# A change to a kernel

A Trainium2 kernel in Tile for eight cores. Each change is traced through the code before it is run; then its result is given, and at the end why.

## The inputs

From the reference program:

~~~python
D_MODEL = 1024
BATCH = 1
SEQ = 256
DEPTH = 1
DEC_BATCH = 1
DEC_SEQ = 1024
PAST_LEN = 128
SSD_WIDTH = D_MODEL
SSD_HEADDIM = 64
SSD_HEADS = SSD_WIDTH // SSD_HEADDIM
SSD_GROUPS = 2
SSD_HPG = SSD_HEADS // SSD_GROUPS
SSD_STATE = 128
SSD_CHUNK = 128
CONV_K = 5
CONV_CH = SSD_WIDTH + 2 * SSD_GROUPS * SSD_STATE
GLA_HEADS = 4
GLA_KEY = D_MODEL // 2
GLA_VAL = D_MODEL
GLA_DK = GLA_KEY // GLA_HEADS
GLA_DV = GLA_VAL // GLA_HEADS
GLA_LOWRANK = 16
GLA_GATE_NORM = 16.0
GLA_CHUNK = 64
MIX_WIDTH = SSD_WIDTH + GLA_VAL
IN_SIZES = (SSD_WIDTH, SSD_WIDTH, SSD_GROUPS * SSD_STATE, SSD_GROUPS * SSD_STATE, SSD_HEADS, SSD_HEADS,
            GLA_KEY, GLA_KEY, GLA_VAL, GLA_VAL, GLA_LOWRANK)
IN_PROJ = sum(IN_SIZES)
MEM_TOKENS = 256
MEM_HEADS = 4
MEM_HD = D_MODEL // MEM_HEADS
D_FF = 4 * D_MODEL
ALPHA = (2 * DEPTH) ** 0.25
BETA = (8 * DEPTH) ** -0.25
LN_EPS = 1e-5
RMS_EPS = 1e-5
kernel_name = "hybrid_ssd_gla_memory_encoder"
_first_inputs = setup_float32
~~~

The reference program's inputs, by name, type and shape, before any split over the cores:

~~~text
x_prompt: bfloat16 [1, 256, 1024]
x_sample: bfloat16 [1, 1024, 1024]
mem_prompt: bfloat16 [1, 256, 1024]
mem_sample: bfloat16 [1, 256, 1024]
w_in: bfloat16 [1, 1024, 5680]
conv_w: bfloat16 [1, 5, 1536]
conv_b: bfloat16 [1, 1536]
a_log_f: bfloat16 [1, 16]
a_log_b: bfloat16 [1, 16]
dt_bias_f: bfloat16 [1, 16]
dt_bias_b: bfloat16 [1, 16]
d_skip: bfloat16 [1, 16]
ssd_norm_g: bfloat16 [1, 1024]
w_gk_f: bfloat16 [1, 16, 512]
b_gk_f: bfloat16 [1, 512]
w_gk_b: bfloat16 [1, 16, 512]
b_gk_b: bfloat16 [1, 512]
gla_norm_g: bfloat16 [1, 256]
w_out: bfloat16 [1, 2048, 1024]
ln1_g: bfloat16 [1, 1024]
ln1_b: bfloat16 [1, 1024]
w_mq: bfloat16 [1, 1024, 1024]
w_mk: bfloat16 [1, 1024, 1024]
w_mv: bfloat16 [1, 1024, 1024]
w_mo: bfloat16 [1, 1024, 1024]
ln2_g: bfloat16 [1, 1024]
ln2_b: bfloat16 [1, 1024]
w_ff1: bfloat16 [1, 1024, 4096]
w_ff2: bfloat16 [1, 4096, 1024]
ln3_g: bfloat16 [1, 1024]
ln3_b: bfloat16 [1, 1024]
~~~

## The kernel

This version passes the check below. Parts that the changes do not touch are left out, as marked.

~~~python
import numpy as np
import ml_dtypes
from concourse import mybir
import concourse.bass as bass
BF = mybir.dt.bfloat16
F32 = mybir.dt.float32
AF = mybir.ActivationFunctionType
OP = mybir.AluOpType
PSUM = bass.MemoryType.PSUM
RG = [list(range(8))]
ALPHA = 2.0 ** 0.25
T = 1280
NCH = 10
NPART = 2
def input_shard_spec():
    return {}
def _consts():
    j = np.arange(128)[:, None].astype(np.float64)
    s = np.arange(128)[None, :].astype(np.float64)
    one = np.ones((128, 1))
    jc = j
    le = (j <= s) * 1.0
# ... lines 23 to 38 left out
def kernel(tc, ins, outs):
    nc = tc.nc
    P = {k: (v[0] if len(v.shape) > 0 else v) for k, v in ins.items()}
# ... lines 42 to 45 left out
    vpid = nc.vector.partition_id()
    gpid = nc.gpsimd.partition_id()
    apid = nc.scalar.partition_id()
    tpid = nc.tensor.partition_id()
    sS, pS, grpS = spid % 2, spid // 2, spid // 4
    sV, pV = vpid % 2, vpid // 2
    sG, pG = gpid % 2, gpid // 2
    sA = apid % 2
    def ds(start, n):
        return bass.ds(start, n)
    import contextlib
    es = contextlib.ExitStack()
    with es:
        keep = es.enter_context(tc.tile_pool(name="keep", bufs=1))
        wring = es.enter_context(tc.tile_pool(name="wring", bufs=4))
        cst = keep.tile([128, cpack.shape[1]], BF, name="cst")
        def C(n):
            o, w = coff[n]
            return cst[:, o:o + w]
        ident = C("ident")
        sendo = keep.tile([128, 4, 2, 2, 160], BF, name="sendo")
        sendy = keep.tile([128, 4, 2, 2, 160], BF, name="sendy")
        recvo = keep.tile([128, 8, 2, 160], BF, name="recvo")
        xres = keep.tile([128, 8, 160], BF, name="xres")
        eps = keep.tile([128, 1], F32, name="eps")
        nc.vector.memset(eps[:], 1e-5)
        prm = keep.tile([128, 56], F32, name="prm")
        R_LN = {1: (0, 8), 2: (16, 24), 3: (32, 40)}
        R_SSDG = 48
        np_, ns_ = 32 // NPART, 128 // NPART
        PT = np_ + ns_
        mixes = contextlib.ExitStack()
        with mixes:
            mx = mixes.enter_context(tc.tile_pool(name="mx", bufs=1))
            wk = mixes.enter_context(tc.tile_pool(name="wk", bufs=2))
            wcp = mixes.enter_context(tc.tile_pool(name="wcp", bufs=4))
            pmm = mixes.enter_context(tc.tile_pool(name="pmm", bufs=3, space=PSUM))
            ptp = mixes.enter_context(tc.tile_pool(name="ptp", bufs=2, space=PSUM))
            psm = mixes.enter_context(tc.tile_pool(name="psm", bufs=3, space=PSUM))
            wr = win.rearrange("(k p) n -> p k n", p=128)
            perm = keep.tile([128, 128], BF, name="perm")
            permd = nc.inline_tensor(np.concatenate([np.eye(128), np.eye(128)[::-1]], 0).astype(ml_dtypes.bfloat16), name="permd")
            NCK = 5
            xn = mx.tile([128, NCK, 1024], BF, name="xn", tag="xn")
            def load_x(c):
                if c == 0:
                    src = P["x_prompt"][ds(sS * 128, 128), :]
                else:
                    src = P["x_sample"][ds((c - 1) * 128 + sS * (7 - 2 * (c - 1)) * 128, 128), :]
                nc.sync.dma_start(out=xn[:, c, :], in_=src)
            nc.sync.dma_start(out=perm[:], in_=permd[ds(sS * 128, 128), :])
            load_x(0)
            w_t = mx.tile([128, 8, 304], BF, name="w_t", tag="wth")
            nc.sync.dma_start(out=w_t[:, :, 0:256], in_=wr[:, :, ds(3616 + pS * 256, 256)])
            nc.scalar.dma_start(out=w_t[:, :, 256:288], in_=wr[:, :, 2560:2592])
            nc.scalar.dma_start(out=w_t[:, :, 288:304], in_=wr[:, :, 5664:5680])
# ... lines 102 to 106 left out
            xh = mx.tile([4, 1024], BF, name="xh", tag="xh")
            for i in range(2):
                nc.sync.dma_start(out=xh[i:i + 1, :], in_=P["x_prompt"][ds(128 + i - sS * (1 + 2 * i), 1), :])
                nc.sync.dma_start(out=xh[2 + i:3 + i, :], in_=P["x_sample"][ds(512 + i - sS * (1 + 2 * i), 1), :])
            wc = {}
            def load_c(names, cols):
                t = wcp.tile([128, 8, 256], BF, name="wcs")
                o = 0
                for (st, n) in cols:
                    nc.sync.dma_start(out=t[:, :, o:o + n], in_=wr[:, :, ds(st, n)])
                    o += n
                for i, n in enumerate(names):
                    wc[n] = t[:, :, 128 * i:128 * i + 128]
            load_c(("k0", "q0"), ((3104 + pS * 128, 128), (2592 + pS * 128, 128)))
            wgk = mx.tile([17, 256], BF, name="wgk")
            dtb = mx.tile([128, 32], BF, name="dtb")
            alog = mx.tile([128, 32], BF, name="alog")
            fbw = mx.tile([17, 2, 128], BF, name="fbw")
            for d, (w, b) in enumerate((("w_gk_f", "b_gk_f"), ("w_gk_b", "b_gk_b"))):
                nc.gpsimd.dma_start(out=fbw[0:16, d, :], in_=P[w][:, ds(pG * 128, 128)])
                nc.gpsimd.dma_start(out=fbw[16:17, d, :], in_=P[b][ds(pG * 128, 128)].unsqueeze(0))
            for d, (b, a) in enumerate((("dt_bias_f", "a_log_f"), ("dt_bias_b", "a_log_b"))):
                nc.gpsimd.dma_start(out=dtb[:, 16 * d:16 * d + 16], in_=P[b].partition_broadcast(128))
                nc.gpsimd.dma_start(out=alog[:, 16 * d:16 * d + 16], in_=P[a].partition_broadcast(128))
            prow = mx.tile([26, 128], BF, name="prow")
            cwo = [pG * 256, pG * 256 + 128, 1024 + (gpid // 4) * 128, 1280 + (gpid // 4) * 128]
            for i in range(4):
                nc.gpsimd.dma_start(out=prow[5 * i:5 * i + 5, :], in_=P["conv_w"][:, ds(cwo[i], 128)])
            nc.gpsimd.dma_start(out=prow[20:22, :], in_=P["conv_b"][ds(cwo[0], 256)].rearrange("(a b) -> a b", b=128))
            for i in range(2, 4):
                nc.gpsimd.dma_start(out=prow[20 + i:21 + i, :], in_=P["conv_b"][ds(cwo[i], 128)].unsqueeze(0))
            nc.gpsimd.dma_start(out=prow[24:26, :], in_=P["gla_norm_g"].rearrange("(a b) -> a b", b=128))
            dsk = mx.tile([128, 16], BF, name="dsk")
            nc.gpsimd.dma_start(out=dsk[:], in_=P["d_skip"].partition_broadcast(128))
            prow2 = mx.tile([56, 128], BF, name="prow2")
            for i, n in enumerate(["ln1_g", "ln1_b", "ln2_g", "ln2_b", "ln3_g", "ln3_b", "ssd_norm_g"]):
                nc.gpsimd.dma_start(out=prow2[8 * i:8 * i + 8, :], in_=P[n].rearrange("(a b) -> a b", b=128))
            load_c(("x0", "x1"), ((1024 + pS * 256, 256),))
            load_c(("B0", "C0"), ((2048 + grpS * 128, 128), (2304 + grpS * 128, 128)))
# ... lines 146 to 148 left out
            def load_w(key, src, eng):
                t = wring.tile([128, 8, 1024], BF, name="wt")
                for q4 in range(4):
                    eng.dma_start(out=t[:, 2 * q4:2 * q4 + 2, :], in_=src[:, 2 * q4:2 * q4 + 2, :])
                ring[key] = t
            wo = P["w_out"].rearrange("(k p) n -> p k n", p=128)
            xrt = wring.tile([128, 8, 1024], BF, name="wt")
            xrecvG = xrt[:, 0:4, :].rearrange("p a (b f) -> p (a b) f", b=2)
            xrecvS = xrt[:, 4:8, :].rearrange("p a (b f) -> p (a b) f", b=2)
            load_w("wo0", wo[:, 0:8, :], nc.sync)
            load_w("wo1", wo[:, 8:16, :], nc.sync)
            load_w("mq", P["w_mq"].rearrange("(k p) n -> p k n", p=128), nc.sync)
            mn = []
            for m in range(2):
                t = wcp.tile([128, 2, 1024], BF, name="wcs")
                nc.sync.dma_start(out=t[:], in_=P["mem_prompt" if m == 0 else "mem_sample"].rearrange("(a p) n -> p a n", p=128))
                mn += [t[:, 0, :], t[:, 1, :]]
            XW = 648
            xT = keep.tile([128, 8, XW], BF, name="xT", tag="xT")
            nc.gpsimd.memset(sendo[:], 0.0)
            nc.gpsimd.memset(sendy[:], 0.0)
            nc.vector.memset(xT[:, :, 0:2], 0.0)
            nc.vector.memset(xT[:, :, 132:134], 0.0)
            v = mx.tile([128, NCK, 256], BF, name="v")
            dtr = mx.tile([128, NCK, 32], F32, name="dtr")
            lrT = mx.tile([32, NCK * 128], BF, name="lrT")
            nc.vector.memset(lrT[:], 1.0)
            sp = mx.tile([128, NCK, 256], BF, name="sp", tag="sp")
            def cs(c):
                return slice(c * 128, (c + 1) * 128)
            def xs_(c):
                o = 2 if c == 0 else 134 + (c - 1) * 128
                return slice(o, o + 128)
            def front_tp(c):
                tp = ptp.tile([128, 8, 128], BF, name="tp")
                for k in range(8):
                    nc.tensor.transpose(tp[:, k, :], xn[:, c, k * 128:(k + 1) * 128], perm[:])
                nc.vector.tensor_copy(xT[:, 0:5, xs_(c)], tp[:, 0:5, :])
                nc.scalar.copy(xT[:, 5:8, xs_(c)], tp[:, 5:8, :])
            def front_mm(c):
                pt = pmm.tile([128, 304], F32, name="mm")
                for k in range(8):
                    nc.tensor.matmul(pt[:], xT[:, k, xs_(c)], w_t[:, k, :], start=(k == 0), stop=(k == 7))
                lrt = wk.tile([128, 16], BF, name="lrt")
                nc.vector.tensor_copy(lrt[:], pt[:, 288:304])
                nc.vector.tensor_copy(dtr[:, c, :], pt[:, 256:288])
                nc.scalar.copy(v[:, c, :], pt[:, 0:256])
                return lrt
            def front_lr(c, lrt):
                tp2 = ptp.tile([128, 8, 128], BF, name="tp")
                nc.tensor.transpose(tp2[0:16, 0, :], lrt[:], ident)
                return nc.vector.tensor_copy(lrT[0:16, cs(c)], tp2[0:16, 0, :])
            with tc.manual_schedule(engines={mybir.EngineType.PE, mybir.EngineType.DVE, mybir.EngineType.Activation}):
                front_tp(0)
                front_tp(1)
                prev = None
                for c in range(NCK):
                    lrt = front_mm(c)
                    if c + 2 < NCK:
                        front_tp(c + 2)
                    if prev is not None:
                        front_lr(*prev)
                    prev = (c, lrt)
                lastf = front_lr(*prev)
            tp = ptp.tile([128, 8, 128], BF, name="tp")
# ... lines 214 to 217 left out
            XR = [(2, 0, 128), (134, 128, 512)]
            def proj(name, evac):
                for (x0, t0, n) in XR:
                    pm = pmm.tile([128, 512], F32, name="mm")
                    for k in range(8):
                        nc.tensor.matmul(pm[:, 0:n], wc[name][:, k, :], xT[:, k, x0:x0 + n], start=(k == 0), stop=(k == 7))
                    evac(pm[:, 0:n], t0, n)
            qT = mx.tile([128, 640], BF, name="qT", tag="qT")
            kT = mx.tile([128, 640], BF, name="kT", tag="kT")
            proj("k0", lambda ps, t0, n: nc.vector.tensor_copy(kT[:, t0:t0 + n], ps))
            proj("q0", lambda ps, t0, n: nc.vector.tensor_scalar(out=qT[:, t0:t0 + n], in0=ps, scalar1=128.0 ** -0.5, scalar2=None, op0=OP.mult))
            tp = ptp.tile([128, 8, 128], BF, name="tp")
            nc.tensor.transpose(tp[:, 0, 0:26], prow[:], ident[0:26, 0:26])
            cwb = mx.tile([128, 26], F32, name="cwb")
            nc.vector.tensor_copy(cwb[:], tp[:, 0, 0:26])
            cwf = mx.tile([128, 4, 5], F32, name="cwf")
            for k in range(5):
                nc.vector.tensor_copy(cwf[:, :, k:k + 1], cwb[:, 0:20].rearrange("p (i k) -> p i k", k=5)[:, :, ds(k + sV * (4 - 2 * k), 1)])
            dg = mx.tile([128, 20, 128], BF, name="dg", tag="dg")
# ... lines 237 to 240 left out
            dskf = mx.tile([128, 2], F32, name="dskf")
            for h2 in range(2):
                nc.vector.tensor_copy(dskf[64 * h2:64 * h2 + 64, :], dsk[64 * h2:64 * h2 + 64, :].rearrange("p (q t h) -> p q t h", t=2, h=2)[:, ds(pV, 1), :, h2:h2 + 1].rearrange("p q t h -> p (q t h)"))
            diagD = mx.tile([128, 2, 128], BF, name="diagD")
# ... lines 245 to 249 left out
            for c in range(NCK):
                pg = psm.tile([128, 256], F32, name="sm")
                nc.tensor.matmul(pg[:], lrT[0:17, cs(c)], wgk[:], start=True, stop=True)
                nc.scalar.activation(sp[:, c, :], pg[:], AF.Softplus, scale=-1.0)
            dts = mx.tile([128, NCK, 32], F32, name="dts")
            nc.vector.tensor_tensor(out=dtr[:], in0=dtr[:], in1=dtb[:].unsqueeze(1).broadcast_to((128, NCK, 32)), op=OP.add)
            lsp = nc.scalar.activation(dts[:], dtr[:], AF.Softplus)
            aneg = mx.tile([128, 32], F32, name="aneg")
            with tc.issue_after(lsp.ins):
                nc.scalar.activation(aneg[:], alog[:], AF.Exp)
            dt8 = mx.tile([128, NCK, 8], F32, name="dt8")
            an8 = mx.tile([128, 8], F32, name="an8")
# ... lines 262 to 265 left out
            a8 = mx.tile([128, NCK, 8], F32, name="a8")
            nc.vector.scalar_tensor_tensor(out=a8[:], in0=dt8[:], scalar=-1.0, in1=an8[:].unsqueeze(1).broadcast_to((128, NCK, 8)), op0=OP.mult, op1=OP.mult)
            a8b = mx.tile([128, 8, NCK], BF, name="a8b")
# ... lines 269 to 274 left out
            pd = psm.tile([128, 2, 8, NCK], F32, name="sm")
            nc.tensor.matmul(pd[:, 0, 0:4, :].rearrange("p d c -> p (d c)"), C("gt"), aA, start=True, stop=True)
            nc.tensor.matmul(pd[:, 0, 4:8, :].rearrange("p d c -> p (d c)"), C("lt"), aB, start=True, stop=True)
            nc.tensor.matmul(pd[:, 1].rearrange("p d c -> p (d c)"), C("ones"), a8b[:].rearrange("p d c -> p (d c)"), start=True, stop=True)
            dec = mx.tile([128, 2, 8, NCK], F32, name="dec")
            nc.scalar.activation(dec[:], pd[:], AF.Exp)
            Eall = mx.tile([128, NCK, 4, 128], BF, name="Eall")
            Call = mx.tile([128, 8, 4, 128], BF, name="Call")
            for c in range(NCK):
                am = wk.tile([128, 8, 128], BF, name="am")
                for i8 in range(8):
                    eng = nc.gpsimd if i8 % 3 == 2 else nc.vector
                    eng.tensor_scalar(out=am[:, i8, :], in0=C("gt") if i8 < 4 else C("lt"), scalar1=a8[:, c, i8:i8 + 1], scalar2=1.0, op0=OP.mult, op1=OP.mult)
                pe = psm.tile([128, 4, 128], F32, name="sm")
                for h in range(4):
                    nc.tensor.matmul(pe[:, h, :], am[:, h, :], C("le"), start=True, stop=False)
                    nc.tensor.matmul(pe[:, h, :], am[:, 4 + h, :], C("ge"), start=False, stop=True)
                nc.scalar.activation(Eall[:, c], pe[:], AF.Exp)
                for d in range(2):
                    if d == 0 and c <= 1:
                        continue
                    pa = psm.tile([128, 4, 128], F32, name="sm")
                    for h in range(4):
                        nc.tensor.matmul(pa[:, h, :], a8b[:, 4 * d + h, c:c + 1].broadcast_to((128, 128)), C("le") if d == 0 else C("ge"), start=True, stop=True)
                    nc.scalar.activation(Call[:, c if d else 3 + c], pa[:], AF.Exp)
            qt = mx.tile([128, NCK, 2, 128], BF, name="qt")
            kt = mx.tile([128, NCK, 2, 128], BF, name="kt")
            gsc = mx.tile([128, NCK, 4], F32, name="gsc")
            ktok = mx.tile([128, NCK, 2, 128], BF, name="ktok")
            for c in range(NCK):
                pS_ = psm.tile([128, 2, 130], F32, name="sm")
                nc.tensor.matmul(pS_[:, 0, :], sp[:, c, 0:128], C("lec"), start=True, stop=True)
                nc.tensor.matmul(pS_[:, 1, :], sp[:, c, 128:256], C("gec"), start=True, stop=True)
                eq = wk.tile([128, 2, 128], BF, name="eq")
                ek = wk.tile([128, 2, 128], BF, name="ek")
# ... lines 310 to 314 left out
                tp = ptp.tile([128, 8, 128], BF, name="tp")
# ... lines 316 to 318 left out
            hp = mx.tile([128, 8, 256], BF, name="hp")
            gsx = mx.tile([128, NCK, 2], F32, name="gsx")
            nc.vector.tensor_tensor(out=gsx[:, 0:4, 0], in0=gsc[:, 0:4, 1], in1=gsc[:, 1:5, 0], op=OP.mult)
            nc.vector.tensor_tensor(out=gsx[:, 1:5, 1], in0=gsc[:, 1:5, 3], in1=gsc[:, 0:4, 2], op=OP.mult)
            xsG = mx.tile([128, 512], BF, name="xsG")
            xsS = mx.tile([128, 512], BF, name="xsS")
            xrG = mx.tile([128, 512], BF, name="xrG", tag="xh")
            xrS = mx.tile([128, 512], BF, name="xrS")
            def exchange(dst, src):
                with tc.collective(replica_groups=RG, shared_outs=[dst], sems=1) as cc:
                    (rs,) = cc.sems
                    inc = cc.remote_dma_broadcast_einops(dst, src[:], remote_sem=rs, repeat="R P F -> S P R F")
                    cc.wait_inc(rs, inc, acquire=[dst])
            for (c0, c1, q) in ((0, 1, 0), (1, 5, 1)):
                u = None
                for c in range(c0, c1):
                    pu = psm.tile([128, 256], F32, name="sm")
                    nc.tensor.matmul(pu[:], ktok[:, c, 0, :], v[:, c, :], start=True, stop=True)
                    un = wk.tile([128, 256], F32, name="uA", tag="u")
                    if u is None:
                        nc.vector.tensor_copy(un[:], pu[:])
                    else:
                        nc.vector.scalar_tensor_tensor(out=un[:], in0=u[:], scalar=gsx[:, c - 1, 0:1], in1=pu[:], op0=OP.mult, op1=OP.add)
                    u = un
                    if c == c1 - 1:
                        nc.scalar.activation(xsG[:, q * 256:(q + 1) * 256], u[:], AF.Copy, scale=gsc[:, c, 1:2])
                    else:
                        nc.scalar.activation(hp[:, 4 + c, :], u[:], AF.Copy, scale=gsx[:, c, 0:1])
            exchange(xrecvG, xsG)
            CT = {}
            for i, n in enumerate(("x0", "x1", "B0", "C0")):
                cb = mx.tile([128, XW], BF, name="cb%d" % (i % 2), tag="cb%d" % (i % 2))
                for hh in range(2):
                    pm = pmm.tile([128, 512], F32, name="mm")
# ... lines 353 to 355 left out
                CT[n] = mx.tile([128, 640], BF, name="ct_" + n)
                for (o, t0, nn) in ((0, 0, 128), (132, 128, 512)):
                    pm = pmm.tile([128, 512], F32, name="mm")
# ... lines 359 to 361 left out
            wx = mx.tile([128, NCK, 16], F32, name="wx")
            nc.vector.tensor_copy(wx[:, :, 0:8], dt8[:])
            nc.vector.tensor_tensor(out=wx[:, :, 8:16], in0=dt8[:], in1=dec[:, 0].rearrange("p d c -> p c d"), op=OP.mult)
            xw = mx.tile([128, NCK, 16, 64], BF, name="xw", tag="xn")
            Bt = mx.tile([128, NCK, 128], BF, name="Bt")
            hin = mx.tile([128, NCK, 2, 256], BF, name="hin", tag="wth")
            for c in range(NCK):
                tp = ptp.tile([128, 8, 128], BF, name="tp")
# ... lines 370 to 372 left out
                xt_ = wk.tile([128, 2, 128], BF, name="xt_")
                nc.scalar.copy(xt_[:], tp[:, 0:2, :])
                for kd, eng, xsrc in ((1, nc.vector, tp[:, 0:2, :]), (0, nc.gpsimd, xt_[:])):
                    eng.tensor_tensor(out=xw[:, c, 8 * kd:8 * kd + 8, :].rearrange("p (k h) d -> p k h d", h=4),
                                      in0=xsrc.rearrange("p t (h d) -> p (t h) d", h=2).unsqueeze(1).broadcast_to((128, 2, 4, 64)),
                                      in1=wx[:, c, 8 * kd:8 * kd + 8].rearrange("p (k h) -> p k h", h=4).unsqueeze(3).broadcast_to((128, 2, 4, 64)), op=OP.mult)
                nc.scalar.copy(Bt[:, c, :], tp[:, 2, :])
            def bdec(c, d):
                return dec[:, 1, 4 * d:4 * d + 4, c:c + 1].broadcast_to((128, 4, 64))
            def st_mm(c, d):
                pu = psm.tile([128, 256], F32, name="sm")
                nc.tensor.matmul(pu[:], Bt[:, c, :], xw[:, c, 8 + 4 * d:12 + 4 * d, :].rearrange("p h d -> p (h d)"), start=True, stop=True)
                return pu
            def r4(ap):
                return ap.rearrange("p (h d) -> p h d", h=4)
            for (c0, c1, q) in ((0, 1, 0), (1, 5, 1)):
                u = None
                for c in range(c0, c1):
                    pu = st_mm(c, 0)
                    last = c == c1 - 1
                    un = wk.tile([128, 256], F32, name="wA", tag="w")
                    if u is None:
                        nc.vector.tensor_copy(un[:], pu[:])
                    else:
                        nc.vector.tensor_tensor(out=r4(un[:]), in0=r4(u[:]), in1=bdec(c, 0), op=OP.mult)
                        nc.vector.tensor_tensor(out=un[:], in0=un[:], in1=pu[:], op=OP.add)
                    u = un
                    nc.scalar.copy(xsS[:, q * 256:(q + 1) * 256] if last else hin[:, c + 1, 0, :], u[:])
            exchange(xrecvS, xsS)
            tp = ptp.tile([128, 8, 128], BF, name="tp")
            nc.tensor.transpose(tp[:, 0, 0:56], prow2[:], ident[0:56, 0:56])
            nc.vector.tensor_copy(prm[:], tp[:, 0, 0:56])
            loc = mx.tile([128, 3, 256], BF, name="loc")
            u = None
            for c in (4, 3, 2):
                pu = st_mm(c, 1)
                un = wk.tile([128, 256], F32, name="wB", tag="w")
                if u is None:
                    nc.vector.tensor_copy(un[:], pu[:])
                else:
                    nc.vector.tensor_tensor(out=r4(un[:]), in0=r4(u[:]), in1=bdec(c, 1), op=OP.mult)
                    nc.vector.tensor_tensor(out=un[:], in0=un[:], in1=pu[:], op=OP.add)
                u = un
                nc.scalar.copy(loc[:, c - 2, :], u[:])
            dB = mx.tile([128, NCK, 4], F32, name="dB")
# ... lines 418 to 421 left out
            zs = mx.tile([128, 2, 640], BF, name="zs", tag="sp")
            gs = mx.tile([128, 2, 640], BF, name="gs")
            for t in range(2):
                proj("g%d" % t, lambda ps, t0, n: silus.append(nc.scalar.activation(gs[:, t, t0:t0 + n], ps, AF.Silu)))
                nc.gpsimd.tensor_scalar(out=gs[:, t, :], in0=gs[:, t, :], scalar1=cwb[:, 24 + t:25 + t], scalar2=1.0, op0=OP.mult, op1=OP.mult)
            for t in range(2):
                proj("z%d" % t, lambda ps, t0, n: silus.append(nc.scalar.activation(zs[:, t, t0:t0 + n], ps, AF.Silu)))
            with tc.issue_after(silus[-1].ins), tc.high_priority():
                nc.scalar.preload_act_table_set("natural_log_exp_and_others")
            G = mx.tile([128, NCK, 4, 128], BF, name="G")
            for c in range(NCK):
                pc = psm.tile([128, 128], F32, name="sm")
                nc.tensor.matmul(pc[:], CT["B0"][:, cs(c)], CT["C0"][:, cs(c)], start=True, stop=True)
                pfb = wk.tile([128, 2, 128], BF, name="pfb")
                nc.vector.tensor_tensor(out=pfb[:, 0, :], in0=pc[:], in1=C("le"), op=OP.mult)
                nc.vector.tensor_tensor(out=pfb[:, 1, :], in0=pc[:], in1=C("ge"), op=OP.mult)
                for d in range(2):
                    nc.vector.tensor_tensor(out=G[:, c] if d == 0 else Eall[:, c], in0=Eall[:, c], in1=pfb[:, d, :].unsqueeze(1).broadcast_to((128, 4, 128)), op=OP.mult)
                    if d == 0 and c <= 1:
                        continue
                    nc.gpsimd.tensor_tensor(out=Call[:, c if d else 3 + c], in0=Call[:, c if d else 3 + c], in1=CT["C0"][:, cs(c)].unsqueeze(1).broadcast_to((128, 4, 128)), op=OP.mult)
            x2z = mx.tile([128, NCK, 128], BF, name="x2z", tag="kT")
            nc.gpsimd.memset(x2z[:], 0.0)
            x1m = mx.tile([128, NCK, 128], BF, name="x1m", tag="qT")
            for c in range(NCK):
                x1 = psm.tile([128, 128], F32, name="sm")
                x2 = psm.tile([128, 64], F32, name="sm")
                q0, k0, q1, k1 = qt[:, c, 0, :], kt[:, c, 0, :], qt[:, c, 1, :], kt[:, c, 1, :]
                nc.tensor.matmul(x1[0:64, :], k0[:, 0:64], q0, start=True, stop=True)
                nc.tensor.matmul(x1[64:128, 64:128], k0[:, 64:128], q0[:, 64:128], start=True, stop=True)
                nc.tensor.matmul(x1[64:128, 0:64], k1[:, 64:128], q1[:, 0:64], start=True, stop=True)
                nc.tensor.matmul(x2[64:128, :], k1[:, 64:128], q1[:, 64:128], start=True, stop=True)
                nc.tensor.matmul(x2[0:64, :], k1[:, 0:64], q1[:, 0:64], start=True, stop=True)
                nc.vector.tensor_tensor(out=x1m[:, c, :], in0=x1[:], in1=C("m1"), op=OP.mult)
                nc.vector.tensor_tensor(out=x2z[0:64, c, 0:64], in0=x2[0:64, :], in1=C("m2")[0:64, :], op=OP.mult)
                nc.vector.tensor_tensor(out=x2z[64:128, c, 64:128], in0=x2[64:128, :], in1=C("m2")[64:128, :], op=OP.mult)
            def pick(dst, src):
                nc.vector.tensor_copy(dst[:], src[:, ds(pV * 2 + 1 - sV, 1), :].rearrange("p a f -> p (a f)"))
            pick(xrG, xrecvG)
            for (c0, c1, q) in ((0, 1, 0), (1, 5, 1)):
                u = None
                for c in range(c1 - 1, c0 - 1, -1):
                    if u is None:
                        nc.scalar.activation(hp[:, c, :], xrG[:, q * 256:(q + 1) * 256], AF.Copy, scale=gsc[:, c, 2:3])
                    else:
                        nc.scalar.activation(hp[:, c, :], u[:], AF.Copy, scale=gsx[:, c + 1, 1:2])
                    if c == c0:
                        break
                    pu = psm.tile([128, 256], F32, name="sm")
                    nc.tensor.matmul(pu[:], ktok[:, c, 1, :], v[:, c, :], start=True, stop=True)
                    un = wk.tile([128, 256], F32, name="uB", tag="u")
                    if u is None:
                        nc.vector.scalar_tensor_tensor(out=un[:], in0=xrG[:, q * 256:(q + 1) * 256], scalar=gsc[:, c, 2:3], in1=pu[:], op0=OP.mult, op1=OP.add)
                    else:
                        nc.vector.scalar_tensor_tensor(out=un[:], in0=u[:], scalar=gsx[:, c + 1, 1:2], in1=pu[:], op0=OP.mult, op1=OP.add)
                    u = un
            with tc.high_priority():
                pick(xrS, xrecvS)
                for c in (3, 2, 1):
                    for h in range(4):
                        nc.vector.scalar_tensor_tensor(out=hin[:, c, 1, 64 * h:64 * h + 64], in0=xrS[:, 256 + 64 * h:320 + 64 * h], scalar=dB[:, c, h:h + 1], in1=loc[:, c - 1, 64 * h:64 * h + 64], op0=OP.mult, op1=OP.add)
            def hst(c, d, h):
                if d == 1 and c == 0:
                    return xrS[:, 64 * h:64 * h + 64]
                if d == 1 and c == 4:
                    return xrS[:, 256 + 64 * h:320 + 64 * h]
                return hin[:, c, d, 64 * h:64 * h + 64]
            memT = []
            for m in range(4):
                if m % 2 == 0:
                    mt = wcp.tile([128, 8, 256], BF, name="wcs")
                memT.append(mt[:, :, 128 * (m % 2):128 * (m % 2) + 128])
                tp = ptp.tile([128, 8, 128], BF, name="tp")
# ... lines 495 to 497 left out
            wm = wcp.tile([128, 8, 256], BF, name="wcs")
            nc.sync.dma_start(out=wm[:, :, 0:128], in_=P["w_mk"].rearrange("(k p) n -> p k n", p=128)[:, :, ds(spid * 128, 128)])
            nc.sync.dma_start(out=wm[:, :, 128:256], in_=P["w_mv"].rearrange("(k p) n -> p k n", p=128)[:, :, ds(spid * 128, 128)])
            kvs = wcp.tile([128, 1024], BF, name="kvs", tag="wcs")
            pk = pmm.tile([128, 512], F32, name="mm")
            pv = pmm.tile([128, 512], F32, name="mm")
# ... lines 504 to 507 left out
                    nc.tensor.matmul(pv[:, m * 128:(m + 1) * 128], memT[m][:, k, :], wm[:, k, 128:256], start=(k == 0), stop=(k == 7))
            nc.scalar.copy(kvs[:, 0:512], pk[:])
            nc.scalar.copy(kvs[:, 512:1024], pv[:])
            kva = wring.tile([128, 8, 1024], BF, name="kva", tag="wt")
            with tc.collective(replica_groups=RG, shared_outs=[kva[:]], sems=1) as cc:
                (rs,) = cc.sems
                inc = cc.remote_dma_broadcast_einops(kva[:], kvs[:], remote_sem=rs, repeat="R P F -> S P R F")
                cc.wait_inc(rs, inc, acquire=[kva[:]])
            def sput(blk, c, src, mul):
                sb, blk = (sendy, blk) if blk < 2 else (sendo, blk - 2)
                if c == 0:
                    dst = sb[:, :, ds(sV, 1), blk, :].rearrange("p j e (h t) -> p (j e) h t", h=NPART)[:, :, :, ns_:PT]
                    f = lambda a: a.rearrange("p (r h t) -> p r h t", r=4, h=NPART)
                else:
                    dst = sb[:, c - 1, ds(sV, 1), blk, :].rearrange("p e (h t) -> p (e h) t", h=NPART)[:, :, 0:ns_]
                    f = lambda a: a.rearrange("p (h t) -> p h t", h=NPART)
                nc.vector.tensor_tensor(out=dst, in0=f(src), in1=f(mul), op=OP.mult)
            oT = mx.tile([128, 2, 640], BF, name="oT", tag="dg")
            grs = mx.tile([128, 640], BF, name="grs", tag="cb0")
            osqs = {}
            def gla_norm(c):
                pq = psm.tile([128, 128], F32, name="sm")
                for t in range(2):
                    nc.tensor.matmul(pq[:], C("o256"), osqs[c][:, t, :], start=(t == 0), stop=(t == 1))
                gl = wk.tile([128, 128], F32, name="gl")
                nc.scalar.activation(gl[:], pq[:], AF.Ln, bias=eps[:])
                nc.scalar.activation(grs[:, cs(c)], gl[:], AF.Exp, scale=-0.5)
                for t in range(2):
                    sput(2 + t, c, oT[:, t, cs(c)], grs[:, cs(c)])
            for c in range(NCK):
                po = pmm.tile([128, 2, 128], F32, name="mm")
                for t in range(2):
                    ts_ = slice(128 * t, 128 * t + 128)
                    nc.tensor.matmul(po[:, t, :], v[:, c, ts_], x2z[:, c, :], start=True, stop=False)
                    nc.tensor.matmul(po[:, t, :], v[:, c, ts_], x1m[:, c, :], start=False, stop=False)
                    if c > 1:
                        nc.tensor.matmul(po[:, t, :], hp[:, 3 + c, ts_], qt[:, c, 0, :], start=False, stop=False)
                    nc.tensor.matmul(po[:, t, :], hp[:, c, ts_], qt[:, c, 1, :], start=False, stop=True)
                osqs[c] = osq = wk.tile([128, 2, 128], BF, name="osq")
                nc.scalar.activation(osq[:], po[:], AF.Square)
# ... lines 548 to 550 left out
            gla_norm(NCK - 1)
            with tc.collective(replica_groups=RG, shared_outs=[recvo[:]], sems=1) as cc:
                (rs,) = cc.sems
                inc = cc.remote_dma_broadcast_einops(recvo[:].rearrange("p r b t -> p r (b t)"), sendo[:].rearrange("p j e b t -> p (j e) (b t)"), remote_sem=rs, rearrange="R P S F -> S P R F")
                cc.wait_inc(rs, inc, acquire=[recvo[:]])
            for c in range(NCK):
                for t in range(2):
                    py = psm.tile([128, 128], F32, name="sm")
                    nc.tensor.matmul(py[:], diagD[:, t, :], CT["x%d" % t][:, cs(c)], start=True, stop=False, skip_group_check=True)
                    for h2 in range(2):
                        h = 2 * t + h2
# ... lines 562 to 569 left out
        recvb = keep.tile([128, 8, 2, 160], BF, name="recvb", tag="xT")
        with tc.collective(replica_groups=RG, shared_outs=[recvb[:]], sems=1) as cc:
            (rs,) = cc.sems
            inc = cc.remote_dma_broadcast_einops(recvb[:].rearrange("p r b t -> p r (b t)"), sendy[:].rearrange("p j e b t -> p (j e) (b t)"), remote_sem=rs, rearrange="R P S F -> S P R F")
            cc.wait_inc(rs, inc, acquire=[recvb[:]])
        tk = es.enter_context(tc.tile_pool(name="tk", bufs=1))
        tw = es.enter_context(tc.tile_pool(name="tw", bufs=2))
        pm_ = es.enter_context(tc.tile_pool(name="pm", bufs=4, space=PSUM))
        pb_ = es.enter_context(tc.tile_pool(name="pb", bufs=1, space=PSUM))
        ptt = es.enter_context(tc.tile_pool(name="ptt", bufs=2, space=PSUM))
        wr2 = es.enter_context(tc.tile_pool(name="wr2", bufs=3))
# ... lines 581 to 584 left out
        def load_x2(key, src):
            t = wr2.tile([128, 8, 1024], BF, name="wx")
            for q4 in range(4):
                nc.sync.dma_start(out=t[:, 2 * q4:2 * q4 + 2, :], in_=src[:, 2 * q4:2 * q4 + 2, :])
            ring[key] = t
# ... lines 590 to 593 left out
        def rsq(out, in_):
            lnv = tw.tile(list(out.shape), F32, name="lnv")
            nc.scalar.activation(lnv[:], in_, AF.Ln, bias=eps[:])
            nc.scalar.activation(out, lnv[:], AF.Exp, scale=-0.5)
        def ln_stats(hb, sq):
            ps = ptt.tile([128, 2, PT], F32, name="st", tag="tp")
            for k in range(8):
                nc.tensor.matmul(ps[:, 0, :], C("o1024"), hb[:, k, :], start=(k == 0), stop=(k == 7))
            for k in range(8):
                nc.tensor.matmul(ps[:, 1, :], C("o1024"), sq[:, k, :], start=(k == 0), stop=(k == 7))
            return ps
        def ln_apply(ps, hb, li, out):
            m2 = tw.tile([128, PT], F32, name="m2")
            nc.scalar.activation(m2[:], ps[:, 0, :], AF.Square)
            mu = tw.tile([128, PT], BF, name="mu")
            nc.vector.tensor_copy(mu[:], ps[:, 0, :])
            var = tw.tile([128, PT], F32, name="var")
            nc.vector.tensor_tensor(out=var[:], in0=ps[:, 1, :], in1=m2[:], op=OP.subtract)
            rstd = tw.tile([128, PT], BF, name="rstd")
            rsq(rstd[:], var[:])
            t = tw.tile([128, 8, PT], BF, name="lnt")
# ... lines 615 to 625 left out
        def residual(ps, prev, hb, sq, g, w=4):
            ms = slice(w * g, w * g + w)
            nc.vector.scalar_tensor_tensor(out=hb[:, ms, :], in0=prev[:, ms], scalar=ALPHA, in1=ps[:], op0=OP.mult, op1=OP.add)
            nc.scalar.activation(sq[:, ms, :], hb[:, ms, :], AF.Square)
        def hbsq():
            return tw.tile([128, 8, PT], BF, name="hb"), tw.tile([128, 8, PT], BF, name="sq")
        def cols(pt_):
            return slice(pt_ * PT, (pt_ + 1) * PT)
        def rcv(buf, eng_s, pt_):
            return buf[:].rearrange("p (q e) b t -> p q e b t", e=2)[:, :, ds(eng_s, 1), :, cols(pt_)].rearrange("p q e b t -> p q (e b) t")
        ogt = {}
        with tc.manual_schedule(engines={mybir.EngineType.PE}):
            acc = {}
            for pt_ in range(NPART):
                mixo = tw.tile([128, 4, 2, PT], BF, name="mixo")
                nc.gpsimd.tensor_copy(mixo[:], rcv(recvo, sG, pt_))
                for g in range(2):
                    acc[pt_, g] = pm_.tile([128, 4, PT], F32, name="mm")
# ... lines 644 to 647 left out
            for pt_ in range(NPART):
                ysq = tw.tile([128, 4, 2, PT], BF, name="sq")
                nc.scalar.activation(ysq[:], rcv(recvb, sA, pt_), AF.Square)
                pn = ptt.tile([128, 2, PT], F32, name="pn", tag="tp")
# ... lines 652 to 654 left out
                rs_ = tw.tile([128, 2, PT], BF, name="rs_")
                rsq(rs_[:], pn[:])
                mix = tw.tile([128, 4, 2, PT], BF, name="mix")
# ... lines 658 to 661 left out
            def wo_y(pt_, g, hb, sq):
                for m in range(4 * g, 4 * g + 4):
                    for k in range(8):
                        nc.tensor.matmul(acc[pt_, g][:, m % 4, :], ring["wo0"][:, k, m * 128:(m + 1) * 128], mixy[pt_][:, k // 2, k % 2, :], start=False, stop=(k == 7), skip_group_check=True)
                residual(acc[pt_, g], xres[:, :, cols(pt_)], hb, sq, g)
            X1, X2 = {}, {}
            for pt_ in range(NPART):
                X1[pt_] = tk.tile([128, 8, PT], BF, name="x1_%d" % pt_)
                X2[pt_] = tk.tile([128, 8, PT], BF, name="x2_%d" % pt_)
            H = {pt_: hbsq() for pt_ in range(NPART)}
# ... lines 672 to 679 left out
            QM, PE_, OT = {}, {}, {}
            def mq(pt_):
                x1 = X1[pt_]
                QM[pt_] = qm = tw.tile([128, 8, PT], BF, name="qm")
                for g in range(2):
                    ps = pm_.tile([128, 4, PT], F32, name="mm")
                    for m in range(4 * g, 4 * g + 4):
                        for k in range(8):
                            nc.tensor.matmul(ps[:, m % 4, :], ring["mq"][:, k, m * 128:(m + 1) * 128], x1[:, k, :], start=(k == 0), stop=(k == 7))
                    if g:
                        nc.scalar.activation(qm[:, 4 * g:4 * g + 4, :], ps[:], AF.Copy, scale=1.0 / 16)
                    else:
                        nc.vector.tensor_scalar(out=qm[:, 4 * g:4 * g + 4, :], in0=ps[:], scalar1=1.0 / 16, scalar2=None, op0=OP.mult)
            groups = ((0, ns_, 2), (ns_, np_, 0))
            def scores(pt_):
                qm = QM[pt_]
                sc = pb_.tile([128, 4, 256], F32, name="sc")
# ... lines 697 to 700 left out
                mxv = tw.tile([PT, 4], F32, name="mxv")
                sm = tw.tile([PT, 4], F32, name="sm")
                PE_[pt_] = pe = tw.tile([PT, 4, 256], BF, name="pe")
                ri = tw.tile([PT, 4], F32, name="ri")
# ... lines 705 to 712 left out
            def pvmm(pt_):
                pe = PE_[pt_]
                pT = tw.tile([128, 8, PT], BF, name="pT")
                OT[pt_] = oT = tw.tile([128, 8, PT], BF, name="oT")
                tp = ptt.tile([128, 8, 128], BF, name="tp")
# ... lines 718 to 723 left out
                for g in range(2):
                    po = pm_.tile([128, 4, PT], F32, name="mm")
# ... lines 726 to 730 left out
                    if g:
                        nc.vector.tensor_copy(oT[:, 4 * g:4 * g + 4, :], po[:])
                    else:
                        nc.scalar.copy(oT[:, 4 * g:4 * g + 4, :], po[:])
            def mo(pt_, g, hb, sq):
                ps = pm_.tile([128, 4, PT], F32, name="mm")
                for m in range(4 * g, 4 * g + 4):
                    for k in range(8):
                        nc.tensor.matmul(ps[:, m % 4, :], ring["mo"][:, k, m * 128:(m + 1) * 128], OT[pt_][:, k, :], start=(k == 0), stop=(k == 7))
                residual(ps, X1[pt_], hb, sq, g)
# ... lines 741 to 745 left out
            H = {pt_: hbsq() for pt_ in range(NPART)}
# ... lines 747 to 760 left out
            HT = {pt_: tk.tile([128, 32, PT], BF, name="ht_%d" % pt_) for pt_ in range(NPART)}
            def ff1(i, pt_):
                for g in range(2):
                    ps = pm_.tile([128, 4, PT], F32, name="mm")
                    for m in range(4 * g, 4 * g + 4):
                        for k in range(8):
                            nc.tensor.matmul(ps[:, m % 4, :], ring["f1_%d" % i][:, k, m * 128:(m + 1) * 128], X2[pt_][:, k, :], start=(k == 0), stop=(k == 7))
                    rl = tw.tile([128, 4, PT], BF, name="rl")
                    nc.scalar.activation(rl[:], ps[:], AF.Relu)
                    nc.vector.tensor_tensor(out=HT[pt_][:, 8 * i + 4 * g:8 * i + 4 * g + 4, :], in0=rl[:], in1=rl[:], op=OP.mult)
# ... lines 771 to 774 left out
            for i in range(2, 4):
                for pt_ in range(NPART):
                    ff1(i, pt_)
            def ff2(pt_, g, hb, sq):
                ps = pm_.tile([128, 2, PT], F32, name="mm")
                for m in range(2 * g, 2 * g + 2):
                    for k in range(32):
                        nc.tensor.matmul(ps[:, m % 2, :], ring["f2_%d" % (k // 8)][:, k % 8, m * 128:(m + 1) * 128], HT[pt_][:, k, :], start=(k == 0), stop=(k == 31))
                residual(ps, X2[pt_], hb, sq, g, 2)
            X3 = {}
            def ln3(pt_, hb, sq):
                st = ln_stats(hb, sq)
                X3[pt_] = x3 = tw.tile([128, 2, 8, PT], BF, name="x3")
                ln_apply(st, hb, 3, x3[:, 0])
                nc.vector.tensor_copy(x3[:, 1, :, 0:ns_], x3[:, 0, :, 0:ns_][:, :, ::-1])
                nc.vector.tensor_copy(x3[:, 1, :, ns_:PT], x3[:, 0, :, ns_:PT][:, :, ::-1])
            def tail(pt_):
                tp = ptt.tile([128, 8, 128], BF, name="tp")
                for k in range(8):
                    nc.tensor.transpose(tp[0:PT, k, :], X3[pt_][:, ds(tpid % 2, 1), k, :].rearrange("p e t -> p (e t)"), ident)
                ot = tw.tile([PT, 1024], BF, name="ot")
                nc.vector.tensor_copy(ot[:, 0:512], tp[0:PT, 0:4].rearrange("p a b -> p (a b)"))
                nc.scalar.copy(ot[:, 512:1024], tp[0:PT, 4:8].rearrange("p a b -> p (a b)"))
                og = wring.tile([PT, 8, 1024], BF, name="og", tag="wt") if pt_ == 0 else wr2.tile([PT, 8, 1024], BF, name="og", tag="wx")
                with tc.collective(replica_groups=RG, shared_outs=[og[:]], sems=1) as cc:
                    (rs,) = cc.sems
                    inc = cc.remote_dma_broadcast_einops(og[:], ot[:], remote_sem=rs, repeat="R P F -> S P R F")
                    cc.wait_inc(rs, inc, acquire=[og[:]])
                ogv = og[:].rearrange("p (j e) n -> p j e n", e=2)
                for o, r0, nt, L, eng in ((1, 0, ns_, 512, nc.sync), (0, ns_, np_, 128, nc.scalar)):
                    dv = outs[o][0].rearrange("(e j h t) n -> e j h t n", e=2, j=4, h=NPART)
                    eng.dma_start(out=dv[0, :, pt_].rearrange("j t n -> t j n"), in_=ogv[r0:r0 + nt, :, 0, :])
                    eng.dma_start(out=dv[1, :, NPART - 1 - pt_][::-1].rearrange("j t n -> t j n"), in_=ogv[r0:r0 + nt, :, 1, :])
            H = {pt_: hbsq() for pt_ in range(NPART)}
            for g in range(4):
# ... lines 810 to 819 left out
~~~

## The check

Each version is built for the chip and then run in the instruction-level simulator with its race detector on. The run must end, and the outputs must be finite and agree with the reference within bounds. A version can fail by a data race, a semaphore race, a deadlock, NaN or inf, wrong values, a read of memory that it has not written, or a refusal by the build. The simulator fills memory that was never written with NaN and refuses most reads of bytes that still belong to an earlier tile. Tile gives a tile its slot at its first write; tiles of one tag take their slots in the order in which the code first writes them, while other ready work may be reordered; a deadlock over slots is found when the kernel is built.

## Change 1, to the kernel above

~~~diff
--- before.py
+++ after.py
@@ -2,6 +2,7 @@
 import ml_dtypes
 from concourse import mybir
 import concourse.bass as bass
+from concourse.replica_groups import get_cc_xor_peer_info
 BF = mybir.dt.bfloat16
 F32 = mybir.dt.float32
 AF = mybir.ActivationFunctionType
@@ -53,6 +54,17 @@
     sA = apid % 2
     def ds(start, n):
         return bass.ds(start, n)
+    def p2p(dst, src, to_rank0, total):
+        with tc.collective(replica_groups=RG, shared_outs=[dst(0)], sems=1, alternate_barrier_sems=True) as cc:
+            (rs,) = cc.sems
+            for arm in tc.SwitchCoreId([mybir.EngineType.Pool], n=256):
+                rank = arm.logical % 8
+                peer = get_cc_xor_peer_info(arm.logical, rank if to_rank0 else 1, node_id_4=arm.node_id_4)
+                cc.remote_dma(dst(rank), src, remote_sem=rs, pid=peer.peer_pid, routing_id=peer.peer_routing_id, dma_engine_mask=peer.peer_dma_mask)
+                if to_rank0 and rank == 0:
+                    cc.wait_inc(rs, total, acquire=[dst(None)])
+            if not to_rank0:
+                cc.wait_inc(rs, total, acquire=[dst(None)])
     import contextlib
     es = contextlib.ExitStack()
     with es:
@@ -152,9 +164,7 @@
                     eng.dma_start(out=t[:, 2 * q4:2 * q4 + 2, :], in_=src[:, 2 * q4:2 * q4 + 2, :])
                 ring[key] = t
             wo = P["w_out"].rearrange("(k p) n -> p k n", p=128)
-            xrt = wring.tile([128, 8, 1024], BF, name="wt")
-            xrecvG = xrt[:, 0:4, :].rearrange("p a (b f) -> p (a b) f", b=2)
-            xrecvS = xrt[:, 4:8, :].rearrange("p a (b f) -> p (a b) f", b=2)
+            kva = wring.tile([128, 8, 1024], BF, name="kva", tag="wt")
             load_w("wo0", wo[:, 0:8, :], nc.sync)
             load_w("wo1", wo[:, 8:16, :], nc.sync)
             load_w("mq", P["w_mq"].rearrange("(k p) n -> p k n", p=128), nc.sync)
@@ -324,11 +334,6 @@
             xsS = mx.tile([128, 512], BF, name="xsS")
             xrG = mx.tile([128, 512], BF, name="xrG", tag="xh")
             xrS = mx.tile([128, 512], BF, name="xrS")
-            def exchange(dst, src):
-                with tc.collective(replica_groups=RG, shared_outs=[dst], sems=1) as cc:
-                    (rs,) = cc.sems
-                    inc = cc.remote_dma_broadcast_einops(dst, src[:], remote_sem=rs, repeat="R P F -> S P R F")
-                    cc.wait_inc(rs, inc, acquire=[dst])
             for (c0, c1, q) in ((0, 1, 0), (1, 5, 1)):
                 u = None
                 for c in range(c0, c1):
@@ -344,7 +349,7 @@
                         nc.scalar.activation(xsG[:, q * 256:(q + 1) * 256], u[:], AF.Copy, scale=gsc[:, c, 1:2])
                     else:
                         nc.scalar.activation(hp[:, 4 + c, :], u[:], AF.Copy, scale=gsx[:, c, 0:1])
-            exchange(xrecvG, xsG)
+            p2p(lambda r: xrG[:], xsG[:], False, 16)
             CT = {}
             for i, n in enumerate(("x0", "x1", "B0", "C0")):
                 cb = mx.tile([128, XW], BF, name="cb%d" % (i % 2), tag="cb%d" % (i % 2))
@@ -398,7 +403,7 @@
                         nc.vector.tensor_tensor(out=un[:], in0=un[:], in1=pu[:], op=OP.add)
                     u = un
                     nc.scalar.copy(xsS[:, q * 256:(q + 1) * 256] if last else hin[:, c + 1, 0, :], u[:])
-            exchange(xrecvS, xsS)
+            p2p(lambda r: xrS[:], xsS[:], False, 16)
             tp = ptp.tile([128, 8, 128], BF, name="tp")
             nc.tensor.transpose(tp[:, 0, 0:56], prow2[:], ident[0:56, 0:56])
             nc.vector.tensor_copy(prm[:], tp[:, 0, 0:56])
@@ -455,9 +460,6 @@
                 nc.vector.tensor_tensor(out=x1m[:, c, :], in0=x1[:], in1=C("m1"), op=OP.mult)
                 nc.vector.tensor_tensor(out=x2z[0:64, c, 0:64], in0=x2[0:64, :], in1=C("m2")[0:64, :], op=OP.mult)
                 nc.vector.tensor_tensor(out=x2z[64:128, c, 64:128], in0=x2[64:128, :], in1=C("m2")[64:128, :], op=OP.mult)
-            def pick(dst, src):
-                nc.vector.tensor_copy(dst[:], src[:, ds(pV * 2 + 1 - sV, 1), :].rearrange("p a f -> p (a f)"))
-            pick(xrG, xrecvG)
             for (c0, c1, q) in ((0, 1, 0), (1, 5, 1)):
                 u = None
                 for c in range(c1 - 1, c0 - 1, -1):
@@ -476,7 +478,6 @@
                         nc.vector.scalar_tensor_tensor(out=un[:], in0=u[:], scalar=gsx[:, c + 1, 1:2], in1=pu[:], op0=OP.mult, op1=OP.add)
                     u = un
             with tc.high_priority():
-                pick(xrS, xrecvS)
                 for c in (3, 2, 1):
                     for h in range(4):
                         nc.vector.scalar_tensor_tensor(out=hin[:, c, 1, 64 * h:64 * h + 64], in0=xrS[:, 256 + 64 * h:320 + 64 * h], scalar=dB[:, c, h:h + 1], in1=loc[:, c - 1, 64 * h:64 * h + 64], op0=OP.mult, op1=OP.add)
@@ -508,7 +509,6 @@
                     nc.tensor.matmul(pv[:, m * 128:(m + 1) * 128], memT[m][:, k, :], wm[:, k, 128:256], start=(k == 0), stop=(k == 7))
             nc.scalar.copy(kvs[:, 0:512], pk[:])
             nc.scalar.copy(kvs[:, 512:1024], pv[:])
-            kva = wring.tile([128, 8, 1024], BF, name="kva", tag="wt")
             with tc.collective(replica_groups=RG, shared_outs=[kva[:]], sems=1) as cc:
                 (rs,) = cc.sems
                 inc = cc.remote_dma_broadcast_einops(kva[:], kvs[:], remote_sem=rs, repeat="R P F -> S P R F")
@@ -796,10 +796,7 @@
                 nc.vector.tensor_copy(ot[:, 0:512], tp[0:PT, 0:4].rearrange("p a b -> p (a b)"))
                 nc.scalar.copy(ot[:, 512:1024], tp[0:PT, 4:8].rearrange("p a b -> p (a b)"))
                 og = wring.tile([PT, 8, 1024], BF, name="og", tag="wt") if pt_ == 0 else wr2.tile([PT, 8, 1024], BF, name="og", tag="wx")
-                with tc.collective(replica_groups=RG, shared_outs=[og[:]], sems=1) as cc:
-                    (rs,) = cc.sems
-                    inc = cc.remote_dma_broadcast_einops(og[:], ot[:], remote_sem=rs, repeat="R P F -> S P R F")
-                    cc.wait_inc(rs, inc, acquire=[og[:]])
+                p2p(lambda r: og[:] if r is None else og[:, r, :], ot[:], True, 96)
                 ogv = og[:].rearrange("p (j e) n -> p j e n", e=2)
                 for o, r0, nt, L, eng in ((1, 0, ns_, 512, nc.sync), (0, ns_, np_, 128, nc.scalar)):
                     dv = outs[o][0].rearrange("(e j h t) n -> e j h t n", e=2, j=4, h=NPART)
~~~

### Trace

1. The hunks, in order.
- Import of `get_cc_xor_peer_info`; no memory touched.
- New helper `p2p(dst, src, to_rank0, total)`: one collective, one semaphore `rs`, a Pool-only switch over core ids, one `cc.remote_dma` per arm, and a wait either inside the rank 0 arm or after the switch.
- `xrt` with views `xrecvG` and `xrecvS` goes from `wring`; `kva` (tag "wt", [128, 8, 1024] BF) is named there instead.
- `exchange` is removed.
- `exchange(xrecvG, xsG)` becomes `p2p` into `xrG` (tag "xh"), total 16.
- `exchange(xrecvS, xsS)` becomes `p2p` into `xrS`, total 16.
- `pick` and its two calls are removed.
- The later `kva` tile line is removed.
- The broadcast of `ot` into `og` becomes `p2p(lambda r: og[:] if r is None else og[:, r, :], ot[:], True, 96)`.

2. Partner choice for the state exchange. The old pick read row `pV * 2 + 1 - sV`. Core 0 has pV=0, sV=0, so row 1. Core 3 has pV=1, sV=1, so row 2. Core 7 has pV=3, sV=1, so row 6. This is rank xor 1. With `to_rank0` False, the helper passes 1 as the xor argument, so core 0 pairs with 1, core 3 with 2 and core 7 with 6. As an xor partner is mutual, each core receives exactly one message, its partner's. The data reaching `xrG` is the row that `pick` used to copy, so the pairing is preserved.

3. Does `xrG` have a writer before its first read, now that `pick` is gone? The writer is the partner's remote DMA into `xrG[:]`, and `cc.wait_inc(rs, total, acquire=[dst(None)])` stands outside the switch, so all eight cores wait. `dst(None)` is `xrG[:]` there because the lambda ignores its argument. The readers are `hp[:, c, :]` with `xrG[:, q * 256:(q + 1) * 256]` and the `scalar_tensor_tensor` on `xrG`; both come after the acquire in the code. [128, 512] BF source and destination agree. Every byte of `xrG` is received.

4. Does the "xh" slot come free in time? `mx` has bufs=1, so `xrG` follows `xh` [4, 1024]. `xh` needs 2048 bytes per partition and `xrG` 1024, so no growth. `xh` is loaded in the front; its reads lie in left-out lines, apparently 214 to 217, ahead of the projections. The remote write lands on the partner's `xh` bytes, which needs the partner's release; `shared_outs=[dst(0)]` names the whole `xrG[:]`, the same declaration by which `recvb` (tag "xT") takes reused bytes. No cycle shows, because no reader of `xh` needs `xrG`.

5. `xrS`. It has its own tag in `mx`, and the wait on all cores acquires it. Its readers are the `hin` loop for c = 3, 2, 1 and `hst` for c = 0 and 4. The columns read are 0 to 255 and 256 to 511, all received. `tc.high_priority()` changes ordering preference only; the data dependency on the acquire remains.

6. The `wring` tag. Before: `xrt`, `wo0`, `wo1`, `mq` first written in that order, then `kva` fifth, on a released slot. After: `wo0`, `wo1`, `mq` and then `kva` at its broadcast, as a tile takes its slot at first write and not at `tile()`. Four slots hold these four, even with no release. One tile fewer enters the ring. Lines 590 to 593 and 747 to 760 are left out, so later members cannot all be listed. Naming `kva` early creates no slot wait by itself.

7. The 16 for a pairwise send. The Trainium skill's DMA page states that a software-generated DMA ends with all 16 engines posting +1, and that only the full count means all data landed. One message then meets 16. Here `dma_engine_mask=peer.peer_dma_mask` is also given; how a mask alters the count of a remote DMA, the Trainium skill does not say.

8. The 96 at the tail. With `to_rank0`, the xor argument is `rank`, so rank 0 targets itself, rank 1 targets 1^1=0, rank 7 targets 7^7=0. Eight messages reach rank 0. At 16 each they sum to 128, and a wait for 96 would pass with messages outstanding. If masks differ by peer, for example four peers at 16 engines and four at 8, the sum is 64+32=96. The printed lines do not settle which. The number is not 8 times 16, and an author wanting 128 would hardly write 96, so it looks derived from the masks. It stays open as a possible early wait.

9. Who writes `og` on cores 1 to 7? `cc.remote_dma(dst(rank), src, ...)` on rank 3 delivers to rank 0's `og[:, 3, :]`; nothing is delivered to rank 3's own memory. Rank 0 receives all of rows 0 to 7 over 80 partitions (ns_=64, np_=16). For ranks 1 to 7 the count of received bytes is zero, and `if to_rank0 and rank == 0:` gives them no wait and no acquire.

10. Who reads `og` on those cores? The lines after the helper are unguarded: `eng.dma_start(out=dv[0, :, pt_]..., in_=ogv[r0:r0 + nt, :, 0, :])` and its `dv[1, ...]` twin. They run on every core: rows 0:64 on sync, rows 64:80 on scalar, both e values, so all of `og[0:80]`. On rank 3, for pt_=0, the source is a `wring` slot last holding a weight tile or `kva`; for pt_=1, a `wr2` slot last holding an `f1` or `f2` style tile. Could the declaration count as a write? `shared_outs=[dst(0)]` names only `og[:, 0, :]`, so seven of eight rows lack even that; the symbolic destination row `og[:, rank, :]` in an arm covers at most one more. The bytes therefore belong to an earlier tile when read. The output of those cores is also not the result, should it be compared.

11. Is `ot` safe as a source on cores that do not wait? `tw` has bufs=2 and `ot` is made twice, for pt_ 0 and 1, so neither slot is rewritten by a third `ot`. That suspicion closes on the count.

12. Back-to-back collectives. Ranks 1 to 7 leave the first tail collective without waiting and may enter the second while rank 0 still waits. `alternate_barrier_sems=True` appears aimed at this; its exact behaviour is not printed.

13. Weighing. The pairwise exchange closes through the wait on every core. The count 96 is a possible early wait that depends on the masks. The unguarded output DMAs on ranks 1 to 7 read `og` without any write to it on every schedule, and this is the more certain fault. What weakens it is whether the simulator's ownership follows each core's actual writes or the build's static accesses; in the latter case, with only rank 0's output compared, the version could pass. The forecast is a refused read of bytes that still hold another tile's data.

Verdict before the run: it reads memory that it has not written, or goes out of bounds (chance of passing: 40 in 100).

### Result

The version read memory that it had not written, or went out of bounds.

~~~text
concourse.bass_interp.WorkerFailure: Worker process crashed during simulation: 5 (exit code 1)
Worker 5 raised RuntimeError: Attempt to read data for sbuf tensor og_4161 (id: 247) accessed memory that's potentially conflicting with
- wt_2092 (line 162, id: 150)
~~~

## Trying a fix

Step 10 found it. Worker 5 is a rank whose `og_4161` nobody fills; its unguarded output DMAs meet `wt_2092`, the `load_w` tile of line 162, so this is the `wring` case, pt_=0. The `wr2` case has the same slip. The repair tried here confines both tails' output DMAs to rank 0.

~~~diff
--- before.py
+++ after.py
@@ -799,8 +799,10 @@
                 p2p(lambda r: og[:] if r is None else og[:, r, :], ot[:], True, 96)
                 ogv = og[:].rearrange("p (j e) n -> p j e n", e=2)
-                for o, r0, nt, L, eng in ((1, 0, ns_, 512, nc.sync), (0, ns_, np_, 128, nc.scalar)):
-                    dv = outs[o][0].rearrange("(e j h t) n -> e j h t n", e=2, j=4, h=NPART)
-                    eng.dma_start(out=dv[0, :, pt_].rearrange("j t n -> t j n"), in_=ogv[r0:r0 + nt, :, 0, :])
-                    eng.dma_start(out=dv[1, :, NPART - 1 - pt_][::-1].rearrange("j t n -> t j n"), in_=ogv[r0:r0 + nt, :, 1, :])
+                for arm in tc.SwitchCoreId([mybir.EngineType.Activation], n=256):
+                    if arm.logical % 8 == 0:
+                        for o, r0, nt in ((1, 0, ns_), (0, ns_, np_)):
+                            dv = outs[o][0].rearrange("(e j h t) n -> e j h t n", e=2, j=4, h=NPART)
+                            nc.scalar.dma_start(out=dv[0, :, pt_].rearrange("j t n -> t j n"), in_=ogv[r0:r0 + nt, :, 0, :])
+                            nc.scalar.dma_start(out=dv[1, :, NPART - 1 - pt_][::-1].rearrange("j t n -> t j n"), in_=ogv[r0:r0 + nt, :, 1, :])
             H = {pt_: hbsq() for pt_ in range(NPART)}
             for g in range(4):
~~~

Only rank 0, whose eight rows of `og` arrive, now reads it, and its reads stay behind the announced count, so the refused read goes on every other core for both tails. New risks are the second switch, on the Activation engine, and outputs that cores 1 to 7 leave unwritten, should they be compared. The count 96 and the single row in `shared_outs` stay open as faults that the first one could hide. Chance of passing: 57 in 100.

The patched version was refused by the build.

~~~text
ValueError: tc.Switch: instruction I-9274 in arm block tile_context_88_test_kernel_switch_I-4453_b255 runs on engine SP, outside the dispatch set Activation — the engine would bypass the arms and this work would never execute. Add SP to the index dict, or move the work out of the Switch.
~~~

### A second try, on top of the first

The run shows nothing against the first try's cause; its patch fell short at build, so whether rank 0 alone reads `og` safely was not tested. The new message says that instruction I-9274, in an arm block ending in b255, runs on engine SP, outside the dispatch set Activation. Of the two kinds of switch now in the code, only the one that the first try added has that set. Its rank 0 arms issue on `nc.scalar` alone, and no printed line puts SP work into an arm, so the instruction is likely one that the build adds to settle arms with unlike DMAs. The message asks for SP in the set or for the work outside. With this cure the output DMAs stay inside, so the set has to name SP too. With it there, the 512-token output can return to `nc.sync`, as change 1 had it.

~~~diff
--- before.py
+++ after.py
@@ -799,10 +799,10 @@
                 p2p(lambda r: og[:] if r is None else og[:, r, :], ot[:], True, 96)
                 ogv = og[:].rearrange("p (j e) n -> p j e n", e=2)
-                for arm in tc.SwitchCoreId([mybir.EngineType.Activation], n=256):
+                for arm in tc.SwitchCoreId([mybir.EngineType.SP, mybir.EngineType.Activation], n=256):
                     if arm.logical % 8 == 0:
-                        for o, r0, nt in ((1, 0, ns_), (0, ns_, np_)):
+                        for o, r0, nt, eng in ((1, 0, ns_, nc.sync), (0, ns_, np_, nc.scalar)):
                             dv = outs[o][0].rearrange("(e j h t) n -> e j h t n", e=2, j=4, h=NPART)
-                            nc.scalar.dma_start(out=dv[0, :, pt_].rearrange("j t n -> t j n"), in_=ogv[r0:r0 + nt, :, 0, :])
-                            nc.scalar.dma_start(out=dv[1, :, NPART - 1 - pt_][::-1].rearrange("j t n -> t j n"), in_=ogv[r0:r0 + nt, :, 1, :])
+                            eng.dma_start(out=dv[0, :, pt_].rearrange("j t n -> t j n"), in_=ogv[r0:r0 + nt, :, 0, :])
+                            eng.dma_start(out=dv[1, :, NPART - 1 - pt_][::-1].rearrange("j t n -> t j n"), in_=ogv[r0:r0 + nt, :, 1, :])
             H = {pt_: hbsq() for pt_ in range(NPART)}
             for g in range(4):
~~~

Both engines that the messages and the patch name now enter the arms, so the refusal over SP should go, and only rank 0 reads `og`, behind its announced count. The build may still place an instruction of a third engine in an arm. Unwritten outputs on cores 1 to 7 and the count 96 have not been tested by a run either, which holds the chance near even. Chance of passing: 52 in 100.

The patched version passed the check.

The run confirms that rank 0 alone may store the outputs and that a set of SP and Activation builds. It was not run on a chip. The patch cures the read in both tails. It gives up the output copies of cores 1 to 7. The second try's "512-token output" is wrong: `outs[1]` is cut into 2 x 4 x 2 x 64 rows, which is 1024 tokens, and the 512 is only the unused `L`. That the build added the SP instruction was a guess at unseen code. The count 96 stood and the run reported no race over it, but the masks stay unprinted.

## Why change 1 failed

The rule, from the message and the stated check: the simulator refuses most reads of bytes that still belong to an earlier tile, this read of `og` among them. A send to one rank makes the receive tile valid on that rank alone. In the passing kernel the broadcast with `repeat=` wrote all eight rows of `og` on every core, which protected the unguarded output lines. On a chip, rank 0's rows would be the same, while the other cores would store whatever earlier tiles left in the slot. That does harm only where their outputs are used; the patched version passed without writing them, so the check likely compares rank 0's outputs alone (not run on a chip).

The trace in hindsight. Steps 9 and 10 decided it, and for the right cause. Step 3, "so all eight cores wait", is false: `cc.wait_inc` only declares a count, and later accesses of `xrG` wait. The same holds for "the wait on all cores acquires it" in step 5 and "the wait on every core" in step 13. Step 9, "gives them no wait and no acquire", is false in effect: the join pads the other arms up to 96, so in the failing version a read of `og` after it does wait, for the padded count, yet no bytes arrive. Step 12's "while rank 0 still waits" is loose: the declaration itself holds no engine, and the later accesses of `og` wait. Step 8's doubt over 96 against 128 is likely settled by the patched version, which keeps 96 and passed, though the masks are not printed. Step 4 rested on left-out lines for the reads of `xh`; step 6 did so for later ring members. Step 6 is also false in "`xrt`, `wo0`, `wo1`, `mq` first written in that order": the three `load_w` calls write their tiles at once, while `xrt` is first written later, by `exchange(xrecvG, xsG)`; the verdict did not rest on it.

To carry over. When a broadcast becomes a send to one rank, check on each other rank who writes the receive tile before unguarded lines after the collective read it.
